# A change to a kernel

A Trainium2 kernel in raw Bass. Each change is traced through the code before it is run; then its result is given, and at the end why.

## The inputs

From the reference program:

~~~python
D_MODEL = 1024
BATCH = 1
SEQ = 256
DEPTH = 1
MEM_LEN = 256
D_CONV = D_MODEL
CONV_KERNEL = 31
D_SHORT = D_MODEL
SHORT_KERNEL = 3
D_POOL = D_MODEL
POOL_WINDOWS = (2, 4, 8, 16)
N_POOL_GROUPS = 4
POOL_GROUP = D_POOL // N_POOL_GROUPS
N_BRANCHES = 3
D_IN_PROJ = 2 * D_CONV + 3 * D_SHORT + D_POOL + N_BRANCHES * D_MODEL
N_XHEADS = 4
XHEAD_DIM = D_MODEL // N_XHEADS
N_EXPERTS = 32
TOP_K = 4
D_EXPERT = D_MODEL
SWIGLU_LIMIT = 7.0
SWIGLU_ALPHA = 1.702
EXPERT_BLOCK = 128
DEEPNORM_ALPHA = float((2 * DEPTH) ** 0.25)
DEEPNORM_BETA = float((8 * DEPTH) ** -0.25)
LN_EPS = 1e-5
DEPTH_2 = 2
HEAD_DIM = 64
N_SB_HEADS = 8
N_MOBA_HEADS = 8
N_ATT_HEADS = N_SB_HEADS + N_MOBA_HEADS
ATT_W = N_ATT_HEADS * HEAD_DIM
SB_QBLOCK = 128
MOBA_BLOCK = 256
MOBA_TOPK = 3
MOBA_QBLOCK = 32
N_RET_HEADS = 4
RET_DK = D_MODEL // N_RET_HEADS
RET_DV = 2 * RET_DK
RET_QK_W = N_RET_HEADS * RET_DK
RET_V_W = N_RET_HEADS * RET_DV
RET_CHUNK = 128
D_FF = -(-8 * D_MODEL // 768) * 256
def setup_inputs(seed=0):
    out = dict(first_inputs(seed))
    for name, value in second_inputs(seed + 1).items():
        if name != "x":
            out[name + "_2"] = value
    return out
def setup_inputs(seed=0):
    import zlib
    import numpy as np
    out = dict(_drawn_inputs(seed))
    spreads = {}
    factors = {'mem_ln_g': 4.962,
     'mem_ln_b': 2.891,
     'ln_a_b': 4.214,
     'b_a_out': 3.791,
     'b_gu': 8.0,
     'b_down': 8.0,
     'ret_gn_2': 2.883}
    for name, (base, spread) in spreads.items():
        noise = np.random.default_rng([zlib.crc32(name.encode()), seed]).standard_normal(out[name].shape)
        drawn = base * np.exp(spread * noise) if base else spread * noise
        out[name] = __import__('jax').numpy.asarray(drawn.astype(out[name].dtype))
    for name, factor in factors.items():
        out[name] = (out[name] * factor).astype(out[name].dtype)
    return out
~~~

## The kernel

This version passes the check below. Parts that the changes do not touch are left out, as marked.

~~~python
from contextlib import ExitStack
import concourse.bass as bass
import numpy as np
from concourse import mybir
F32 = mybir.dt.float32
F32R = mybir.dt.float32r
I32 = mybir.dt.int32
U32 = mybir.dt.uint32
ALU = mybir.AluOpType
ACT = mybir.ActivationFunctionType
AX_X = mybir.AxisListType.X
P = 128
# ... lines 13 to 15 left out
TT = T // P
COLS = 512
RING = 4
HIGHS = 3
ERING = 6
HALF = COLS // 2
# ... lines 22 to 27 left out
CAP = 64
# ... lines 29 to 43 left out
for _name, _n in PARAMS:
    PCOL[_name] = NPARAM
    NPARAM += _n
ROWS = ["ln1_g", "ln1_b", "ln2_g", "ln2_b", "ln3_g", "ln3_b", "final_norm_2"]
CONST1 = [("ident", P), ("later", P), ("before", P), ("slot", P), ("band", len(WINDOWS) * BAND), ("router_b", NEXP)]
CONST2 = [("ret_cos", T), ("ret_sin", T), ("rope_cos", T), ("rope_sin", T), ("swap", P), ("strict", P), ("causal", P)]
C1, NC1, C2, NC2 = {}, 0, {}, 0
for _name, _n in CONST1:
    C1[_name] = NC1
    NC1 += _n
for _name, _n in CONST2:
    C2[_name] = NC2
    NC2 += _n
class Tile:
    def __init__(self, parts):
        self.parts = parts
        self.freed = []
class Block:
    pass
class Unit:
    pass
class Plan:
    def __init__(self):
        self.tiles = []
        self.units = []
        self.groups = 0
        self.products = 0
        self.done = {}
        self.unit_of = {}
        self.loaded = [0] * RING
        self.stops = []
    def tile(self, parts):
# ... lines 76 to 82 stand in the diff
    def stop(self):
        self.stops.append(len(self.units) - 1)
    def block(self, parts, rows=D, token=False):
        b = Block()
        b.kc = rows // P
        b.groups = [self.groups, self.groups + 1]
        self.groups += 2
        b.units = []
        for k0 in range(0, rows, D):
            k1 = min(k0 + D, rows)
            cut, at = [], 0
            for w, c0, n in parts:
                cut.append((w[k0:k1, c0:c0 + n], at, (k1 - k0) // P))
                at += n
            t = self.tile(cut)
            for j in range(2):
                u = Unit()
                u.n, u.tile, u.j, u.token = len(self.units), t, j, token
                u.kc = (k1 - k0) // P // (2 if token else 1)
                u.k_in = j * u.kc if token else 0
                u.k0 = k0 // P + u.k_in
                self.products += 2 if token else 1
                u.done = self.products
                self.units.append(u)
                b.units.append(u)
            t.freed = [("mm_done", self.products)]
        for j, g in enumerate(b.groups):
            last = b.units[-1] if token else b.units[-2 + j]
            self.done[g], self.unit_of[g] = last.done - (1 - j if token else 0), last.n
        return b
    def turn(self):
        b = Block()
# ... lines 115 to 120 left out
def build_program(nc, a, consts1, consts2, decay, params, rows, out):
    with ExitStack() as ctx:
# ... lines 123 to 125 left out
        def sem(name):
            if name not in sems:
                sems[name] = ctx.enter_context(nc.semaphore(name))
            return sems[name]
# ... lines 130 to 139 left out
        w_high = [alias(f"w_high{i}", [P, DC, HALF], ring_at + RING * slot_bytes + i * slot_bytes // 2) for i in range(2)]
        w_high.append(sb("w_high2", [P, DC, HALF], F32R))
# ... lines 142 to 184 left out
        plan = Plan()
# ... lines 186 to 222 left out
        xk, xv, mix = [], [], []
        def plan_values(i):
            xv.append(plan.block([(a["w_xv"][0], 512 * i, 512)], token=True))
# ... lines 226 to 232 left out
        for i in range(2):
            mix.append(plan.block([(a["w_mix_out"][0], 512 * i, 512)], token=True))
# ... lines 235 to 244 left out
        N1, PRODUCTS1, UNITS1 = len(plan.tiles), plan.products, len(plan.units)
# ... lines 246 to 297 left out
        loaded = [sem(f"loaded{i}") for i in range(RING)]
# ... lines 299 to 304 left out
        def at(t):
            return ring[t.slot]
        def ahead(g):
            u = plan.unit_of[g]
            return min([u + HIGHS - 1] + [stop for stop in plan.stops if stop >= u])
        def raw_part(u):
            if u.token:
                return at(u.tile)[:, u.k_in:u.k_in + u.kc, :]
            return at(u.tile)[:, 0:u.kc, u.j * HALF:(u.j + 1) * HALF]
        def low_part(u):
            if u.token:
                return ring_low[u.tile.slot][:, u.k_in:u.k_in + u.kc, :]
            return ring_low[u.tile.slot][:, 0:u.kc, u.j * HALF:(u.j + 1) * HALF]
        def high_part(u):
            high = w_high[u.n % HIGHS]
            if u.token:
                return high[:, :, :].rearrange("p c n -> p (c n)").rearrange("p (k n) -> p k n", n=COLS)[:, 0:u.kc, :]
            return high[:, 0:u.kc, :]
        def wait_evac(eng, g):
            eng.wait_ge(evac[g % BANKS], g // BANKS + 1)
        def wait_evac_all(eng, blocks):
            gs = [g for b in blocks for g in b.groups]
# ... lines 327 to 422 left out
        s_m = split("mix", m_sum, split_big(2), split_big(7))
# ... lines 424 to 432 left out
        def units_of(*blocks):
            return [u.n for b in blocks for u in b.units]
# ... lines 435 to 439 left out
                self.n = Norm.count = Norm.count + 1
                if centre:
                    Norm.centred += 1
                self.c = Norm.centred if centre else None
        def cols(name):
            return lambda c: pc(name, c)
        n_conv = Norm(conv, sq, conv, cols("ln_a_g"), cols("ln_a_b"), mean_w, 0)
        def mcol(layer, j):
            return lambda c: mod[:, 48 * layer + DC * j + c:48 * layer + DC * j + c + 1]
        def scol(k):
            return lambda c: gscale[:, DC * k + c:DC * k + c + 1]
        t_mem = Turn(turn_mem, mem_tok, cols("mem_ln_g"), cols("mem_ln_b"), memT)
        t_1 = Turn(turn_1, tokens(8), cols("ln1_g"), cols("ln1_b"), x1T)
        t_2 = Turn(turn_2, tokens(8), cols("ln2_g"), cols("ln2_b"), x2T)
        inv_diag = [k1("before"), k1("slot")]
        t_h = [Turn(turn_h[k], x_tok, scol(k), mcol(k // 2, 3 * (k % 2)), big(6), inv_diag) for k in range(4)]
        def turned_part(t, i, h):
            g = t.block.groups[2 * i + h]
            return g, [(t.dst[:, 4 * h + k, P * i:P * (i + 1)], bank[g % BANKS][:, P * k:P * (k + 1)], 4 * h + k)
                       for k in range(4)]
        block = ctx.enter_context(nc.Block())
        @block.sync
        def _(sp):
            sp.dma_start(xT[:, 0:4, :], a["xT"][0:512, :].rearrange("(c p) t -> p c t", p=P)).then_inc(sem("x_in"), 16)
            sp.dma_start(xT[:, 4:8, :], a["xT"][512:D, :].rearrange("(c p) t -> p c t", p=P)).then_inc(sem("x_in"), 16)
            def load_tile(t):
                if t.n >= RING and not N1 <= t.n < N1 + RING:
                    for name, value in plan.tiles[t.n - RING].freed:
                        sp.wait_ge(sem(name), value)
                for w, at_col, kc in t.parts:
                    if w is None:
                        sp.dma_start(ring[t.slot][:, :, 0:256],
# ... lines 472 to 478 stand in the diff
                load_tile(t)
            sp.dma_start(mem_tok, a["mem"].rearrange("(i p) f -> p i f", p=P)).then_inc(sem("mem_in"), 16)
# ... lines 481 to 487 stand in the diff
                    sp.wait_ge(sem("x_scores"), XHEADS)
                    sp.dma_start(rows_2, rows[:, 2 * D:4 * D]).then_inc(sem("rows_in"), 16)
                load_tile(t)
            def gu_tile(e, k):
                src = a["w_gu"][0][e, 2 * P * k:2 * P * (k + 1), :]
                sp.dma_start(gu_ring[k], src.rearrange("(p k) n -> p k n", p=P)).then_inc(mloaded[k], 16)
            def down_tile(e, k):
                src = a["w_down"][0][e, 4 * P * k:4 * P * (k + 1), :]
                sp.dma_start(down_ring[k], src.rearrange("(p k) n -> p k n", p=P)).then_inc(mloaded[4 + k], 16)
            final = {n % RING: n for n in range(N1)}
            for k in sorted(final, key=final.get) + list(range(RING, ERING)):
                if final.get(k) == xo[0].units[0].tile.n:
                    sp.wait_ge(sem("x_split"), s_attn[2])
                    sp.dma_start(rw, a["router_w"][0].rearrange("(k p) e -> p k e", p=P)).then_inc(sem("router_in"), 16)
                    sp.dma_start(bdown[0:NEXP, :], a["b_down"][0]).then_inc(sem("router_in"), 16)
                if k < RING:
                    for name, value in plan.tiles[final[k]].freed:
                        sp.wait_ge(sem(name), value)
                else:
                    sp.wait_ge(sem("mm_done"), PRODUCTS1)
                if k < RING:
                    gu_tile(0, k)
                else:
                    down_tile(0, k - RING)
            sp.wait_ge(sem("h_tok"), 2)
            sp.dma_start(rows_3, rows[:, 4 * D:6 * D]).then_inc(sem("rows_in"), 16)
            sp.dma_start(c2[:, 0:NC2], consts2).then_inc(sem("c2_in"), 16)
            sp.dma_start(dec, decay.rearrange("p (h t) -> p h t", h=RH)).then_inc(sem("c2_in"), 16)
            sp.wait_ge(sem("rounds_ready"), 1)
            n = sp.value_load(nrounds[0:1, 0:1], min_val=1, max_val=T // CAP)
            for k in range(RING):
                sp.wait_ge(m_tile[k], 1)
# ... lines 520 to 524 left out
                    gu_tile((e + 2) % NEXP, k)
                for k in range(2):
                    sp.wait_ge(m_tile[RING + k], e + 1)
                    down_tile((e + 1) % NEXP, k)
            for k in range(2):
                sp.wait_ge(m_tile[RING + k], rest + 1)
                down_tile(NEXP - 1, k)
            for t in plan.tiles[N1:]:
                if t.n < N1 + RING:
                    sp.wait_ge(m_tile[t.slot], n * NEXP)
                if t.n == down[1][0].units[0].tile.n:
                    sp.wait_ge(sem("ret_split"), RH)
                    sp.dma_start(row_end, rows[:, 6 * D:7 * D]).then_inc(sem("rows_in"), 16)
                load_tile(t)
            for i in range(TT):
                for o in range(2):
                    sp.wait_ge(sem("out_ready"), 2 * i + o + 1)
                    sp.dma_start(out[i * P:(i + 1) * P, 512 * o:512 * (o + 1)],
                                 out_tok[:, i, 512 * o:512 * (o + 1)]).then_inc(sem("out_stored"), 16)
            sp.wait_ge(sem("out_stored"), 32 * TT)
        @block.tensor
        def _(pe):
            def open_group(g):
                if g >= BANKS:
                    pe.wait_ge(evac[g % BANKS], g // BANKS)
                return bank[g % BANKS]
            def arrived(t):
                pe.wait_ge(loaded[t.slot], t.loaded)
            def split_ready(name):
                first, pieces = splits[name][0:2]
                pe.wait_ge(sem("x_split"), first + pieces - pieces // 2 + pieces // 4)
            def feature(b, x, units=(0, 1, 2, 3, 4, 5), turned=None):
# ... lines 557 to 563 stand in the diff
                        for arrival, parts in (("x_high", ((high, x[0]), (low, x[0]))), ("x_split", ((high, x[1]),))):
                            for k in range(u.kc):
                                if k % 4 == 0:
                                    pe.wait_ge(sem(arrival), first + 3 + k // 4)
                                for n, (w, xs) in enumerate(parts):
                                    pe.matmul(acc_bank[:, 0:T], w[:, k, 0:P], xs[:, k, :],
                                              start=k + n == 0 and arrival == "x_high",
                                              stop=k == b.kc - 1 and arrival == "x_split", skip_group_check=True)
# ... lines 572 to 577 stand in the diff
                                mm = pe.matmul(acc_bank[:, ch * T:(ch + 1) * T], w[:, k, ch * P:(ch + 1) * P],
                                               xs[:, kk, :], start=kk + ch + n == 0, stop=kk == b.kc - 1 and n == 2,
                                               skip_group_check=True)
                    mm.then_inc(sem("mm_done"), 1)
            def token(b, x, ready=None, units=(0, 1, 2, 3, 4, 5)):
                for u in [b.units[i] for i in units if i < len(b.units)]:
                    high, low = high_part(u), low_part(u)
                    for i, g in enumerate(b.groups):
                        acc_bank = open_group(g) if u.k0 == 0 else bank[g % BANKS]
                        if i == 0:
                            pe.wait_ge(sem("w_low"), u.n + 1)
                        for k in range(u.kc):
                            kk = u.k0 + k
                            if i == 0 and kk == b.kc // 2 and x[2]:
                                pe.wait_ge(sem("x_split"), x[2])
                            if i == 0 and ready is not None:
                                name, before, chunks = ready
                                pe.wait_ge(sem(name), before + kk // chunks + 1)
                            for n, (xs, w) in enumerate(((x[0], high), (x[0], low), (x[1], high))):
                                mm = pe.matmul(acc_bank[:, :], xs[:, kk, i * P:(i + 1) * P], w[:, k, :],
                                               start=kk + n == 0, stop=kk == b.kc - 1 and n == 2)
                        mm.then_inc(sem("mm_done"), 1)
            def turn(t):
                for i in range(TT):
                    pe.wait_ge(sem("tok_ready"), TT * t.n + i + 1)
                    for h in range(2):
                        turned = open_group(t.block.groups[2 * i + h])
                        for k in range(4):
                            c = 4 * h + k
                            x, dst = t.src[:, i, c * P:(c + 1) * P], turned[:, k * P:(k + 1) * P]
                            if t.scale:
                                mm = pe.matmul(dst, x, t.scale[i], start=True, stop=True)
# ... lines 610 to 694 left out
            feature(xk[1], s_mem, units=(0,))
            norm_var(n_conv)
            ada_reduce(2)
            feature(xk[1], s_mem, units=(1,))
            ada_product(3)
            token(xv[0], s_mem)
# ... lines 701 to 707 left out
            split_ready("mix")
            token(mix[0], s_m)
            ada_reduce(5)
            token(mix[1], s_m)
# ... lines 712 to 715 left out
            token(xv[1], s_mem)
# ... lines 717 to 720 left out
            wait_evac_all(pe, xk + xv + xq)
# ... lines 722 to 823 left out
            def take_expert(it, ahead=True):
                pe.wait_ge(sem("m_xgT"), it + 1)
                expert_gate_up(it, (0, 1))
                if ahead:
# ... lines 828 to 830 left out
                if ahead:
# ... lines 832 to 917 left out
            def rope_swap(n):
                X, blocks = ((q2, aq), (kk2, ak))[n // 2]
                wait_evac(pe, blocks[1].groups[n % 2])
# ... lines 921 to 963 left out
            token(av[0], s_h[0], units=(0,))
            sb_scores(2)
            sb_scores(3)
            token(av[0], s_h[0], units=(1,))
            ada_product(12)
            feature(aq[1], s_h[0], units=(0,))
# ... lines 970 to 973 left out
            feature(aq[1], s_h[0], units=(1,))
# ... lines 975 to 977 left out
            feature(ak[1], s_h[0], units=(0,))
# ... lines 979 to 983 left out
            feature(ak[1], s_h[0], units=(1,))
# ... lines 985 to 987 left out
            token(av[1], s_h[0], units=(0,))
# ... lines 989 to 991 left out
            token(av[1], s_h[0], units=(1,))
# ... lines 993 to 1059 left out
                            mm = pe.transpose(dst[:, ch * T + i * P:ch * T + (i + 1) * P], ret_x[:, i, f:f + P], ident)
                    mm.then_inc(sem("mm_done"), 1)
            token(rv[0], s_h[2])
            token(rv[1], s_h[2])
            pe.wait_ge(sem("ret_rot"), 2)
            for h in range(RH):
                ret_scores(h)
            token(rv[2], s_h[2])
            ret_out(0)
            token(rv[3], s_h[2], units=(0,))
            ret_out(1)
            token(rv[3], s_h[2], units=(1,))
            ret_out(2)
            feature(rg[0], s_h[2], units=(0,))
            ret_out(3)
            feature(rg[0], s_h[2], units=(1,))
            ret_turned(0)
            for h in range(1, RH):
                feature(rg[h], s_h[2])
                ret_turned(h)
            token(ro[0], ret_split, ("ret_split", 0, 4))
            gate_rows(2)
            token(ro[1], ret_split, ("ret_split", 0, 4))
            feed_forward(1)
        @block.scalar
        def _(act):
            steps = [0]
            def link(ins):
                steps[0] += 1
                ins.then_inc(sem("act_step"), 1)
                act.wait_ge(sem("act_step"), steps[0])
            highs = [0]
# ... lines 1092 to 1097 stand in the diff
                    nc.scalar.activation(high_part(u), raw_part(u), ACT.Copy).then_inc(sem("w_high"), 1)
                    highs[0] += 1
            def split_high(name, turned=None, which=None):
                first, pieces, src, high, _ = splits[name]
                if first:
                    act.wait_ge(sem("x_split"), first)
                for k in which or range(pieces):
                    if turned:
                        wait_evac(act, turned.groups[k])
                    nc.scalar.activation(piece(high, k, pieces), piece(src, k, pieces), ACT.Copy).then_inc(sem("x_high"), 1)
            def complete(g):
                if g in plan.unit_of:
                    high_until(ahead(g))
                act.wait_ge(sem("mm_done"), plan.done[g])
            def group(g, op):
                complete(g)
                for ch in range(2):
                    ins = op(ch, bank[g % BANKS][:, ch * T:(ch + 1) * T])
                ins.then_inc(evac[g % BANKS], 1)
            def copy_group(g, dst):
                complete(g)
                nc.scalar.activation(dst, bank[g % BANKS][:, :], ACT.Copy).then_inc(evac[g % BANKS], 1)
            stds = [0]
            def root(i, eps_col):
                stds[0] += 1
                act.wait_ge(sem("spread"), i + 1 + spreads[0])
                nc.scalar.activation(inv[:, i:i + 1], moments[:, i, 1:2], ACT.Sqrt,
                                     bias=eps[:, eps_col:eps_col + 1]).then_inc(sem("std"), 1)
                spreads[0] += 2 * i
            spreads, adds = [0], [0]
            def sum_squares(i, o=None):
                adds[0] += 1
# ... lines 1130 to 1144 left out
            def turn_out(t, i):
                g, parts = turned_part(t, i, 0)
                act.wait_ge(sem("mm_done"), plan.done[g])
                for dst, ps, c in parts:
# ... lines 1149 to 1160 left out
            def first_squares(blocks):
                high_until(ahead(blocks[0].groups[1]))
# ... lines 1163 to 1165 left out
            def gate_row_in(n):
                for o in range(2):
                    act.wait_ge(sem("gate_mm"), 2 * n + o + 1)
                    nc.scalar.activation(gate_row[:, 512 * o:512 * (o + 1)], bank[4 + o][:, :],
                                         ACT.Copy).then_inc(sem("gate_row"), 1)
            def copy_features(blocks, dst):
                for i, b in enumerate(blocks):
                    for j, g in enumerate(b.groups):
                        copy_group(g, dst[:, 4 * i + 2 * j:4 * i + 2 * j + 2, :].rearrange("p c t -> p (c t)"))
            def highs_behind(blocks):
                for b in blocks:
                    for g in b.groups:
                        high_until(ahead(g))
            def copy_tokens(blocks, dst):
                for i, b in enumerate(blocks):
                    for j, g in enumerate(b.groups):
                        copy_group(g, dst[:, j, 512 * i:512 * i + 512])
            def norm_square(n, blocks=None):
                if n.c:
                    act.wait_ge(sem("ln_cen"), n.c)
                for i, c in enumerate(halves(n.src)):
                    if blocks:
                        wait_evac_all(act, blocks[i:i + 1])
# ... lines 1189 to 1194 left out
            def ada_take(i):
# ... lines 1196 to 1198 left out
                nc.scalar.activation(ada_acc[i % 2], ada_bank(i)[:, :], ACT.Copy).then_inc(sem("ada_taken"), 1)
# ... lines 1200 to 1202 left out
            high_until(1)
# ... lines 1204 to 1211 left out
            high_until(units_of(cv[0])[1])
# ... lines 1213 to 1216 left out
            high_until(units_of(pi[0])[1])
# ... lines 1218 to 1223 left out
            high_until(units_of(branch_gate["c", 0])[1])
# ... lines 1225 to 1241 left out
            high_until(units_of(branch_gate["b", 0])[1])
            branch_gates("b", 1, 0, D, sg)
            highs_behind([branch_out["b", 0]])
            high_until(units_of(branch_gate["b", 1])[1])
            ada_take(0)
            branch_gates("b", 1, 1, D, sg)
            highs_behind([branch_out["b", 1]])
            for i in range(TT):
                root(i, 0)
            high_until(units_of(branch_gate["a", 0])[1])
            ada_take(1)
            branch_gates("a", 2, 0, 0, sg_a)
            high_until(units_of(branch_gate["a", 1])[1])
            for i in range(TT):
                turn_out(t_mem, i)
            act.wait_ge(sem("mm_done"), plan.done[turn_mem.groups[3]])
            split_high("mem", turn_mem)
            branch_gates("a", 2, 1, 0, sg_a)
            high_until(units_of(xk[0])[1])
            copy_features(xk[:1], kT)
            norm_square(n_conv)
            ada_take(2)
            high_until(units_of(xv[0])[1])
            norm_std(n_conv)
            for i, chunks in enumerate(halves(conv)):
                act.wait_ge(sem("ln_out"), 2 * n_conv.n - 1 + i)
                for c in range(chunks.start, chunks.stop):
                    ins = nc.scalar.activation(conv[:, c, :], conv[:, c, :], ACT.Silu, bias=n_conv.b(c), scale=n_conv.g(c))
                ins.then_inc(sem("silu_a"), 1)
            for i in range(2):
                act.wait_ge(sem("silu_a"), i + 1)
                split_high("conv", which=(i,))
            copy_features(xk[1:], kT[:, 4:8, :])
            ada_take(3)
            copy_tokens(xv[:1], v_tok)
            highs_behind([branch_out["a", 0], branch_out["a", 1]])
            high_until(units_of(mix[0])[1])
            ada_take(4)
            for i in range(2):
# ... lines 1281 to 1294 stand in the diff
            copy_features(xq, qT)
            high_until(units_of(xo[0])[1])
            for h in range(XHEADS):
                act.wait_ge(sem("x_max"), h + 1)
                for i in range(TT):
                    ins = nc.scalar.activation(half(prob[h])[:, i, :], bank[h][:, i * T:(i + 1) * T], ACT.Exp,
                                               bias=xneg[:, 2 * h + i:2 * h + i + 1], scale=XD ** -0.5,
                                               accum_out=xsum[:, 2 * h + i:2 * h + i + 1])
                ins.then_inc(sem("x_exp"), 1)
            ada_take(8)
            for h in range(XHEADS + 1):
                if h < XHEADS:
                    act.wait_ge(sem("x_turned"), h + 1)
                    nc.scalar.activation(pT[h], bank[h][:, :], ACT.Copy).then_inc(sem("x_pT"), 1)
                if h > 0:
                    act.wait_ge(sem("x_out"), h)
                    nc.scalar.activation(attn[:, 2 * h - 2:2 * h, :].rearrange("p c t -> p (c t)"), bank[h - 1][:, :],
                                         ACT.Copy).then_inc(sem("x_oT"), 1)
            act.wait_ge(sem("x_oT"), XHEADS)
            split_high("attn")
            ada_take(9)
            high_until(units_of(xo[1])[1])
            ready_roots()
            for i in range(TT):
                root(i, 0)
            turn_out(t_2, 0)
            ada_take(10)
            turn_out(t_2, 1)
            ada_take(11)
            act.wait_ge(sem("r_top"), 1)
            for i in range(TT):
                ins = nc.scalar.activation(ex[:, i, :], lg[:, i, :], ACT.Exp, bias=negm[:, i:i + 1])
            ins.then_inc(sem("r_exp"), 1)
            def rows_in(it):
                act.wait_ge(sem("m_gather"), it + 1)
                nc.scalar.activation(xg_s, bank[4][:, :], ACT.Copy).then_inc(sem("m_xg"), 1)
            def inputs_in(it):
                act.wait_ge(sem("m_xturn"), it + 1)
                nc.scalar.activation(xgT.rearrange("p h c j -> p c h j"),
                                     bank[6][:, :].rearrange("p (c h j) -> p c h j", c=4, h=2),
                                     ACT.Copy).then_inc(sem("m_xgT"), 1)
            def halves_in(it):
                act.wait_ge(m_tile[RING - 1], it + 1)
                for b in range(2):
                    nc.scalar.activation(gu_s[b], bank[b][:, :], ACT.Copy).then_inc(sem("m_gus"), 1)
# ... lines 1340 to 1345 left out
            def gates_in(e):
                act.wait_ge(sem("m_gturn"), e + 1)
                nc.scalar.activation(GT, bank[5][:, 0:T], ACT.Copy).then_inc(sem("m_gt"), 1)
            def outputs_in(e):
                act.wait_ge(m_tile[ERING - 1], e + 1)
                nc.scalar.activation(y_s, bank[7][:, :], ACT.Copy).then_inc(sem("m_ys"), 1)
# ... lines 1352 to 1354 left out
            nc.scalar.activation(gateT[0:NEXP, :], bank[7][0:NEXP, 0:T], ACT.Copy).then_inc(sem("r_gateT_in"), 1)
# ... lines 1356 to 1374 left out
            high_until(units_of(aq[0])[0])
            outputs_in(rest + 1)
            ready_roots()
            high_until(units_of(aq[0])[1])
            for i in range(TT):
                root(i, 0)
            turn_rms(t_h[0], "h0", True)
            def feed_forward(layer):
                turn_rms(t_h[2 * layer + 1], ("h1", "h3")[layer])
                for i, b in enumerate(gate_up[layer]):
# ... lines 1385 to 1390 left out
                    if i == 0:
                        high_until(ahead(b.groups[1]))
# ... lines 1393 to 1396 left out
            def sb_copy(p):
                act.wait_ge(sem("a_z"), p + 1)
                nc.scalar.activation(a_z[p], heads2[p % 2], ACT.Copy, scale=HD ** -0.5).then_inc(sem("a_zs"), 1)
# ... lines 1400 to 1408 left out
            def sb_in(k):
                act.wait_ge(sem("a_o"), 2 * k + 2)
                nc.scalar.activation(attn2[:, 2 * k:2 * k + 2, :].rearrange("p c t -> p (c t)"),
                                     bank[a_outs[k] % BANKS][:, :], ACT.Copy).then_inc(evac[a_outs[k] % BANKS], 1)
# ... lines 1413 to 1421 left out
            def soft_turned(m):
# ... lines 1423 to 1425 left out
                nc.scalar.activation(soft_t[m % 2], heads2[1], ACT.Copy).then_inc(sem("b_pT"), 1)
            def soft_in(k):
                act.wait_ge(sem("b_o"), 2 * k + 2)
                nc.scalar.activation(attn2[:, 4 + 2 * k:6 + 2 * k, :].rearrange("p c t -> p (c t)"),
                                     bank[b_outs[k] % BANKS][:, :], ACT.Copy).then_inc(evac[b_outs[k] % BANKS], 1)
# ... lines 1431 to 1434 left out
            high_until(units_of(aq[1])[0])
# ... lines 1436 to 1439 left out
            high_until(units_of(aq[1])[1])
# ... lines 1441 to 1446 left out
            high_until(units_of(ak[1])[0])
# ... lines 1448 to 1477 left out
            high_until(units_of(ao[0])[0])
# ... lines 1479 to 1482 left out
            high_until(units_of(ao[0])[1])
            gate_row_in(0)
            first_squares(ao)
            high_until(units_of(gate_up[0][0])[1])
            feed_forward(0)
            first_squares(down[0])
            high_until(units_of(rq[0])[1])
# ... lines 1490 to 1507 left out
            def ret_high(h):
                act.wait_ge(sem("ret_gated"), h + 1)
                nc.scalar.activation(ret_split[0][:, 4 * h:4 * h + 4, :], ret_g[:, 4 * h:4 * h + 4, :],
                                     ACT.Copy).then_inc(sem("ret_high"), 1)
# ... lines 1512 to 1515 left out
            high_until(units_of(rg[0])[0])
# ... lines 1517 to 1520 left out
            gn_normalise(1)
            gn_root(2)
            high_until(units_of(rg[1])[0])
            gn_normalise(2)
            ret_silu(0, 0)
            gn_root(3)
            high_until(units_of(rg[1])[1])
            gn_normalise(3)
            ret_silu(0, 1)
            ret_high(0)
            for h in range(1, RH):
                for j in range(2):
                    ret_silu(h, j)
                ret_high(h)
            high_until(units_of(ro[0])[-1])
            gate_row_in(2)
            first_squares(ro)
            high_until(units_of(gate_up[1][0])[1])
            feed_forward(1)
            first_squares(down[1])
            high_until(len(plan.units) - 1)
            for i in range(TT):
                sum_squares(i, 1)
                rms_root(i)
        @block.vector
        def _(dve):
            steps = [0]
            def link(ins):
                steps[0] += 1
                ins.then_inc(sem("dve_step"), 1)
                dve.wait_ge(sem("dve_step"), steps[0])
            V = nc.vector
            lows = [0]
# ... lines 1554 to 1559 stand in the diff
            def split_low(name, which=None):
                first, pieces, src, high, low = splits[name]
                for k in which or range(pieces):
                    dve.wait_ge(sem("x_high"), first + k + 1)
                    V.tensor_tensor(piece(low, k, pieces), piece(src, k, pieces), piece(high, k, pieces).bitcast(F32),
                                    ALU.subtract).then_inc(sem("x_split"), 1)
            def bcast(b, n):
                return b.rearrange("p (o t) -> p o t", o=1).to_broadcast([P, n, T])
            def norm_centre(n):
                dve.wait_ge(sem("ln_mean"), n.c)
                V.tensor_tensor(n.src, n.src, bcast(bank[4][:, 0:T], DC), ALU.subtract).then_inc(sem("ln_cen"), 1)
                dve.wait_ge(sem("ln_cen"), n.c)
            def norm_finish(n, affine=True):
                dve.wait_ge(sem("ln_std"), n.n)
                link(V.reciprocal(rstd[:, :], rstd[:, :]))
                mid = n.src if n.c else n.dst
                for i, half_chunks in enumerate(halves(mid)):
                    src, m = n.src[:, half_chunks, :], mid[:, half_chunks, :]
                    ins = V.tensor_tensor(m, src, bcast(rstd[:, :], DC // 2), ALU.mult)
                    if affine:
                        link(ins)
                        for c in range(half_chunks.start, half_chunks.stop):
                            if n.b:
                                ins = V.tensor_scalar(n.dst[:, c, :], mid[:, c, :], n.g(c), n.b(c), ALU.mult, ALU.add)
                            else:
                                ins = V.tensor_scalar(n.dst[:, c, :], mid[:, c, :], n.g(c), None, ALU.mult)
                    ins.then_inc(sem("ln_out"), 1)
                dve.wait_ge(sem("ln_out"), 2 * n.n)
            taps = [0, 0]
            def conv_until(n):
                while taps[0] < n:
                    m = taps[0]
                    pair, tap, c = m // (2 * TAPS_A), m % (2 * TAPS_A) // 2, 2 * (m // (2 * TAPS_A)) + m % 2
# ... lines 1593 to 1610 left out
                        dve.wait_ge(sem("cvb_step"), DC * (tap - 1) + c + 1)
                        V.scalar_tensor_tensor(out=conv_b[:, c, :], in0=cv_pad[:, c, tap:tap + T],
                                               scalar=pc("conv_b_w", tap * DC + c), in1=conv_b[:, c, :], op0=ALU.mult,
                                               op1=ALU.add).then_inc(sem("cvb_step"), 1)
                    taps[1] += 1
            def measure(i, b, src):
                V.bn_stats(stats[:, i, b, :], src[:, i, 512 * b:512 * (b + 1)]).then_inc(sem("measured"), 1)
                measures[0] += 1
            measures = [0]
            spreads, inverses = [0], [0]
            def spread(i):
                dve.wait_ge(sem("measured"), measures[0])
                V.bn_aggr(moments[:, i, :], stats[:, i, :, :].rearrange("p b s -> p (b s)")).then_inc(sem("spread"), 1)
                spreads[0] += 1
            def invert(i):
                inverses[0] += 1
                dve.wait_ge(sem("std"), inverses[0])
                link(V.reciprocal(inv[:, i:i + 1], inv[:, i:i + 1]))
            def normalise(dst, i, src):
                invert(i)
                dve.wait_ge(sem("spread"), spreads[0])
                return V.tensor_scalar(dst[:, i, :], src[:, i, :], moments[:, i, 0:1], inv[:, i:i + 1],
                                       ALU.subtract, ALU.mult)
            def scale_diag(t, i):
                invert(i)
                V.tensor_scalar(t.scale[i], ident, inv[:, i:i + 1], None, ALU.mult).then_inc(sem("tok_ready"), 1)
            def turn_out(t, i):
                g, parts = turned_part(t, i, 1)
                dve.wait_ge(sem("mm_done"), plan.done[g])
                for dst, ps, c in parts:
                    ins = V.tensor_scalar(dst, ps, t.g(c), t.b(c), ALU.mult, ALU.add)
                ins.then_inc(evac[g % BANKS], 1)
# ... lines 1643 to 1649 stand in the diff
                        measure(i, o, x_tok)
                        if o:
                            spread(i)
                            normalise(t.src, i, x_tok).then_inc(sem("tok_ready"), 1)
                turn_out(t, 0)
            def affine(i, src, row, dst, scale=None):
                sl = src[:, i, :]
                g, b = row[:, 0:D], row[:, D:2 * D]
                if scale is None:
                    link(V.tensor_tensor(dst[:, i, :], sl, g, ALU.mult))
                    return V.tensor_tensor(dst[:, i, :], dst[:, i, :], b, ALU.add)
                link(V.scalar_tensor_tensor(out=dst[:, i, :], in0=sl, scalar=scale, in1=g, op0=ALU.mult, op1=ALU.mult))
                return V.scalar_tensor_tensor(out=dst[:, i, :], in0=b, scalar=scale, in1=dst[:, i, :], op0=ALU.mult,
                                              op1=ALU.add)
            V.memset(ones[:, :], 1.0).then_inc(sem("consts_set"), 1)
            V.memset(mean_w[:, :], 1.0 / D).then_inc(sem("consts_set"), 1)
            V.memset(eps[:, 0:1], LN_EPS)
            V.memset(eps[:, 1:2], RMS_EPS)
            V.memset(eps[:, 2:3], GN_EPS).then_inc(sem("consts_set"), 1)
            V.memset(silu_c[:, :], 0.0).then_inc(sem("silu_zero"), 1)
            split_low("x")
            dve.wait_ge(sem("par_in"), 16)
            for i, b in enumerate(glu):
                g = b.groups[1]
                low_until(2 * i + 2)
                wait_evac(dve, b.groups[0])
                dve.wait_ge(sem("mm_done"), plan.done[g])
                for ch in range(2):
                    ins = V.scalar_tensor_tensor(out=a_pad[:, 2 * i + ch, TAPS_A - 1:],
                                                 in0=bank[g % BANKS][:, ch * T:(ch + 1) * T],
                                                 scalar=pc("b_in", 2 * i + ch),
                                                 in1=sg[i % 2][:, ch * T:(ch + 1) * T], op0=ALU.add, op1=ALU.mult)
# ... lines 1682 to 1795 left out
            low_until(units_of(mix[0])[0])
            split_low("mix")
            low_until(units_of(mix[0])[1])
            dve.wait_ge(sem("x_tok_in"), 16)
            add_tokens(t_1, mix, lambda o, ps: V.scalar_tensor_tensor(out=o, in0=o, scalar=ALPHA, in1=ps, op0=ALU.mult,
                                                                      op1=ALU.add))
            low_until(units_of(xv[1])[0])
            turn_out(t_1, 1)
            split_low("x1")
            low_until(units_of(xv[1])[1])
# ... lines 1806 to 1841 left out
            slot = k1("slot")
            def select(it):
                for i in range(TT):
                    ins = V.tensor_scalar(Ssel[i], slot[:, 0:CAP], pos_of[:, i, bass.ds(it, 1)], None, ALU.is_equal)
# ... lines 1846 to 1858 left out
            for k in range(TOPK):
                for i in range(TT):
                    if k == 0:
                        ins = V.tensor_scalar(mask[:, i, :], k1("slot", NEXP), idxf[:, i, 0:1], None, ALU.is_equal)
                    else:
                        ins = V.scalar_tensor_tensor(out=mask[:, i, :], in0=k1("slot", NEXP),
# ... lines 1865 to 1908 left out
            def select_gated(it):
                for i in range(TT):
                    ins = V.tensor_scalar(Gsel[i], slot, pos_of[:, i, bass.ds(it, 1)], gate_of[:, i, bass.ds(it, 1)],
# ... lines 1912 to 1966 left out
            for i in range(TT):
                dve.wait_ge(sem("spread"), spreads[0])
                link(V.scalar_tensor_tensor(out=acc[:, i, :], in0=acc[:, i, :], scalar=moments[:, i, 0:1], in1=g3,
                                            op0=ALU.subtract, op1=ALU.mult))
# ... lines 1971 to 1991 left out
            def sb_logs(p):
                dve.wait_ge(sem("a_ln"), p + 1)
                link(V.scalar_tensor_tensor(out=a_e[p], in0=a_z[p], scalar=0.0, in1=a_e[p], op0=ALU.max, op1=ALU.add))
                link(V.tensor_tensor(a_z[p], a_z[p], a_e[p], ALU.subtract))
                V.tensor_tensor(diag(a_e[p]), diag(a_e[p]), masks("strict"), ALU.mult).then_inc(sem("a_L"), 1)
            def sb_less(p):
                dve.wait_ge(sem("a_after"), p + 1)
                V.tensor_tensor(a_z[p], a_z[p], heads2[p % 2], ALU.subtract).then_inc(sem("a_t"), 1)
# ... lines 2000 to 2086 left out
            def add_gated(n, blocks, then):
                for o, b in enumerate(blocks):
                    for i, g in enumerate(b.groups):
                        low_until(max(plan.unit_of[g], ahead(g) - o))
# ... lines 2091 to 2109 left out
            def feed_forward(layer):
                low_until(units_of(gate_up[layer][0])[1])
                gate_diags(2 * layer + 1, layer, 5, ("h1", "h3")[layer])
                for i, b in enumerate(gate_up[layer]):
                    g = b.groups[1]
                    low_until(ahead(g))
# ... lines 2116 to 2122 left out
                    V.tensor_tensor(low, half(ff_h[i % 2]), high.bitcast(F32),
                                    ALU.subtract).then_inc(sem("ff_hidden"), 1)
# ... lines 2125 to 2145 left out
            for n_, (X, blocks) in enumerate(((q2, rq), (kk2, rk))):
                low_until(units_of(blocks[-1])[1] + 2)
                wait_evac_all(dve, blocks)
# ... lines 2149 to 2155 left out
                link(V.tensor_tensor(x1, x1, rot_t[0], ALU.subtract))
# ... lines 2157 to 2183 left out
            for h in range(RH):
# ... lines 2185 to 2199 left out
                V.tensor_tensor(ret_split[1][:, heads, :], ret_g[:, heads, :], ret_split[0][:, heads, :].bitcast(F32),
                                ALU.subtract).then_inc(sem("ret_split"), 1)
# ... lines 2202 to 2216 left out
def _constants():
    i = np.arange(P)
    t = np.arange(T)
    one = {
# ... lines 2221 to 2223 left out
        "slot": np.tile(np.arange(CAP), (P, 2)),
# ... lines 2225 to 2270 left out
~~~

## The check

Each version is built for the chip and then run in the instruction-level simulator with its race detector on. The run must end, and the outputs must be finite and agree with the reference within bounds. A version can fail by a data race, a semaphore race, a deadlock, NaN or inf, wrong values, a read of memory that it has not written, or a refusal by the build. The simulator fills memory that was never written with NaN and refuses most reads of bytes that still belong to an earlier tile.

## Change 1, to the kernel above

~~~diff
--- before.py
+++ after.py
@@ -76,7 +76,7 @@
         t = Tile(parts)
         t.n = len(self.tiles)
         t.slot = t.n % RING
-        self.loaded[t.slot] += 16 * len(parts)
+        self.loaded[t.slot] += 16 * len(parts) - (0 if t.n else 16)
         t.loaded = self.loaded[t.slot]
         self.tiles.append(t)
         return t
@@ -472,7 +472,8 @@
                                      a["pool_w"][0].rearrange("g (k p) n -> p (g k) n", p=P)).then_inc(loaded[t.slot], 16)
                     else:
                         sp.dma_start(ring[t.slot][:, 0:kc, at_col:at_col + w.shape[1]],
-                                     w.rearrange("(k p) n -> p k n", p=P)).then_inc(loaded[t.slot], 16)
+                                     w.rearrange("(k p) n -> p k n", p=P)).then_inc(
+                                         sem("first_cols") if t.n + at_col == 0 else loaded[t.slot], 16)
             load_tile(plan.tiles[0])
             sp.dma_start(par[:, :], params).then_inc(sem("par_in"), 16)
             for t in plan.tiles[1:4]:
@@ -481,7 +482,7 @@
             sp.dma_start(x_tok, a["x"].rearrange("(i p) f -> p i f", p=P)).then_inc(sem("x_tok_in"), 16)
             sp.dma_start(c1[:, :], consts1).then_inc(sem("c1_in"), 16)
             for t in plan.tiles[4:N1]:
-                if t.n == xv[1].units[0].tile.n:
+                if t.n == xv[1].units[0].tile.n + 1:
                     sp.wait_ge(sem("mixed"), 12)
                     sp.dma_start(rows_1, rows[:, 0:2 * D]).then_inc(sem("rows_in"), 16)
                 if t.n == xo[1].units[0].tile.n:
@@ -557,7 +558,7 @@
                 for u in [b.units[i] for i in units if i < len(b.units)]:
                     g = b.groups[u.j]
                     acc_bank = open_group(g) if u.k0 == 0 else bank[g % BANKS]
-                    pe.wait_ge(sem("w_low"), u.n + 1)
+                    pe.wait_ge(sem("w_low" if u.n else "first_low"), u.n + 1)
                     high, low = high_part(u), low_part(u)
                     if turned and u is b.units[0]:
                         first, pieces = splits[turned][0:2]
@@ -572,6 +573,8 @@
                     for ch in range(1 if turned and u is b.units[0] else 0, 2):
                         for k in range(u.kc):
                             kk = u.k0 + k
+                            if u.n == 0 and ch == 0 and k == 4:
+                                pe.wait_ge(sem("w_low"), 1)
                             if ch == 0 and u.j == 0 and kk == b.kc // 2 and x[2]:
                                 pe.wait_ge(sem("x_split"), x[2])
                             for n, (w, xs) in enumerate(((high, x[0]), (high, x[1]), (low, x[0]))):
@@ -1092,6 +1095,14 @@
             def high_until(n):
                 while highs[0] <= n:
                     u = plan.units[highs[0]]
+                    if u.n == 0:
+                        act.wait_ge(sem("first_cols"), 16)
+                        nc.scalar.activation(high_part(u)[:, 0:4, :], raw_part(u)[:, 0:4, :],
+                                             ACT.Copy).then_inc(sem("first_high"), 1)
+                        nc.scalar.activation(high_part(u)[:, 4:8, :], raw_part(u)[:, 4:8, :],
+                                             ACT.Copy).then_inc(sem("w_high"), 1)
+                        highs[0] += 1
+                        continue
                     act.wait_ge(loaded[u.tile.slot], u.tile.loaded)
                     if u.n >= HIGHS:
                         act.wait_ge(sem("mm_done"), plan.units[u.n - HIGHS].done)
@@ -1281,14 +1292,15 @@
                 act.wait_ge(sem("mixed"), 10 + 2 * i)
                 split_high("mix", which=(i,))
             ada_take(5)
-            high_until(units_of(xv[1])[1])
             ready_roots()
-            for i in range(TT):
-                root(i, 0)
+            root(0, 0)
+            high_until(units_of(xv[1])[0])
+            root(1, 0)
             turn_out(t_1, 0)
             ada_take(6)
             split_high("x1", turn_1, (0, 1))
             turn_out(t_1, 1)
+            high_until(units_of(xv[1])[1])
             split_high("x1", turn_1, (2, 3))
             ada_take(7)
             copy_tokens(xv[1:], v_tok[:, :, 512:1024])
@@ -1554,6 +1566,15 @@
             def low_until(n):
                 while lows[0] <= n:
                     u = plan.units[lows[0]]
+                    if u.n == 0:
+                        dve.wait_ge(sem("first_high"), 1)
+                        V.tensor_tensor(low_part(u)[:, 0:4, :], raw_part(u)[:, 0:4, :],
+                                        high_part(u)[:, 0:4, :].bitcast(F32), ALU.subtract).then_inc(sem("first_low"), 1)
+                        dve.wait_ge(sem("w_high"), 1)
+                        V.tensor_tensor(low_part(u)[:, 4:8, :], raw_part(u)[:, 4:8, :],
+                                        high_part(u)[:, 4:8, :].bitcast(F32), ALU.subtract).then_inc(sem("w_low"), 1)
+                        lows[0] += 1
+                        continue
                     dve.wait_ge(sem("w_high"), u.n + 1)
                     V.tensor_tensor(low_part(u), raw_part(u), high_part(u).bitcast(F32), ALU.subtract).then_inc(sem("w_low"), 1)
                     lows[0] += 1
@@ -1643,7 +1664,7 @@
             def add_tokens(t, blocks, op):
                 for o, b in enumerate(blocks):
                     for i, g in enumerate(b.groups):
-                        low_until(ahead(g))
+                        low_until(max(plan.unit_of[g], ahead(g) - 2 * o))
                         dve.wait_ge(sem("mm_done"), plan.done[g])
                         op(x_tok[:, i, 512 * o:512 * (o + 1)], bank[g % BANKS][:, :]).then_inc(evac[g % BANKS], 1)
                         wait_evac(dve, g)
~~~

### Trace

1. The hunks in diff order.
- `Plan.tile`: tile 0 adds 16 less to `loaded[0]`.
- `load_tile`: the part with `t.n + at_col == 0` increments new semaphore `first_cols`.
- SP: the `rows_1` load and its `mixed` wait move one tile later, behind tile `xv[1]`.
- PE `feature`: unit 0 waits on `first_low`, then on `w_low` at `ch == 0`, `k == 4`.
- ACT `high_until`: unit 0 is made in two halves, incrementing `first_high` and `w_high`.
- ACT at t_1: `high_until(units_of(xv[1])[1])` leaves its place before the roots; `root(0, 0)` now comes first, then unit 0 of `xv[1]`, `root(1, 0)`, and later unit 1.
- DVE `low_until`: unit 0 is made in two halves.
- DVE `add_tokens`: the bound becomes `max(plan.unit_of[g], ahead(g) - 2 * o)`.

2. Counts for tile 0. The `glu` consumer uses groups[0] as the gate and groups[1] as the value, so tile 0 has two parts, at columns 0 and 256. `loaded[0]` becomes 32 - 16 = 16, and only the part at 256 increments it. Unit 0 reads `0:256` behind `first_cols >= 16`; unit 1 reads `256:512` behind `loaded[0] >= 16`. Tile 4 continues from 16, and its load waits for tile 0's `freed` product count. `first_cols` gets exactly one +16, and the Trainium skill (DMA) says that only the full 16 means landed. The sums agree.

3. Halves of unit 0: does any reader get ahead of its writer? ACT writes chunks 0:4 (`first_high`), then 4:8 (`w_high` = 1). DVE waits `first_high >= 1`, writes low 0:4 (`first_low`), waits `w_high >= 1`, then writes low 4:8 (`w_low` = 1). PE waits `first_low >= 1` for k = 0..3, and at k = 4 waits `w_low >= 1` before the first product there. ch = 1 comes after that wait. The raw read on DVE is behind ACT's `first_cols` wait by way of `first_high`. Unit 1 still expects `w_high >= 2` and `w_low >= 2`, and both counters went up once for unit 0. Shapes are `[128, 4, 256]` on both sides, in SBUF, with the same dtypes as the whole-unit form. Nothing is loose here.

4. `rows_1`: does the later load block its consumer? SP now issues tile `xv[1]` first, waiting only for the tile four back to be freed, then waits `mixed >= 12`. That wait is already met by the time mix is split. The write to `rows_1` only gets later, behind the same wait, and `rows_2` still follows at `xo[1]`. The DVE lines that read `rows_1` are left out; nothing printed turns the delay into a cycle.

5. ACT around t_1. Number the units of `mix[0]` as m and m+1. `mix` blocks are appended in a loop and PE runs `token(mix[0], s_m)`, `ada_reduce(5)`, `token(mix[1], s_m)`, so `mix[1]` holds m+2 and m+3, and `xv[1]`, the next weight block in the printed PE lines, holds m+4 and m+5. Which printed call makes highs m+2 and m+3?

6. Before the hunk, ACT runs `highs_behind([branch_out["a", 0], branch_out["a", 1]])`. `ahead` is at most `u + HIGHS - 1` = u + 2, and the last unit of `branch_out["a", 1]` is m-1 if it directly precedes mix, giving m+1. Then `high_until(units_of(mix[0])[1])` gives m+1 again. After it come `ada_take(4)`, two rounds of `mixed` wait plus `split_high("mix", ...)`, and `ada_take(5)`. `split_high` is printed in full and makes no weight highs. So `highs[0]` stands at m+2: units up to m+1 exist. In the old text the next line, `high_until(units_of(xv[1])[1])`, made m+2, m+3, m+4 and m+5. It was the call that served `mix[1]` too.

7. The new text goes from `ada_take(5)` to `ready_roots()` and `root(0, 0)`. `root` does `act.wait_ge(sem("spread"), i + 1 + spreads[0])` before anything else, so ACT stops until DVE has published the spread of row block 0 for t_1.

8. Who raises that spread? DVE `add_tokens(t_1, mix, ...)`. For o = 0 it calls `low_until(max(unit_of, ahead(g)))`. Both groups of a token block name its last unit, m+1, so `ahead` is m+3 unless a stop cuts it. `low_until(m+3)` waits `w_high >= m+4`; ACT has supplied m+2. If a stop caps this bound, DVE continues to o = 1, where `unit_of[g]` is m+3, and `low_until` needs at least that unit. The new `- 2 * o` lowers m+5 to m+3 and no further. `spread(i)` runs only under `if o:`, after `mm_done` for a `mix[1]` group.

9. PE side: `token(mix[1], s_m)` at i = 0 waits `w_low >= m+3` and then `w_low >= m+4`. Those lows come from DVE, which needs `w_high` for m+2 and m+3. No other engine increments `w_high` in the printed code.

10. The cycle is therefore: ACT waits for `spread`; `spread` needs the products of `mix[1]`; these need lows m+2 and m+3; lows need highs m+2 and m+3; highs come from `high_until(units_of(xv[1])[0])`, which follows `root(0, 0)` in ACT's program. ACT's queue is strict FIFO by the Trainium skill's TensorE page, and its waits are taken in program order, so the later call cannot slip ahead.

11. Could a hidden body break the cycle? The middle lines of `ada_take` and the body of `ready_roots` are left out. Elsewhere each is used beside explicit `high_until` calls (`ada_take(9)` then `high_until(units_of(xo[1])[1])`, and `ready_roots()` then `high_until(units_of(aq[0])[1])`), and the printed end of `ada_take` only copies a bank. Nothing printed makes highs in either.

12. Remaining places: unit 1 of `xv[1]` is made after `turn_out(t_1, 1)` on ACT, while DVE asks for it only after `split_low("x1")`. That needs x1 highs 2 and 3, which come next on ACT, so this part has no cycle of its own.

13. Weighing: the split first tile is well ordered, and the moved row load is harmless. The removed `high_until` took the highs of `mix[1]` with it, and the first root now waits on work that needs them. The wait cannot be met on any schedule, so the forecast is a stop of ACT, DVE and PE at `mix[1]`, with the left-out helper bodies as the only reservation.

Verdict before the run: it deadlocks (chance of passing: 12 in 100).

### Result

The version deadlocked.

~~~text
DeadlockException: Deadlock detected!
simulate(): machine quiescent with 51 timeline(s) still parked — deadlock:
  core 0 I-11694: parked on SemWait { wait: SyncWait { sync_type: semaphore, id: 202, ant_name: Some("w_high"), wait_mode: sem_ge_imm, wait_value: Some(53), wait_reg: None }, receive_overhead_ns: 7 }
  core 0 I-13237: parked on SemWait { wait: SyncWait { sync_type: semaphore, id: 96, ant_name: Some("barrier_Pool_Activation_PE_DVE_SP_gather"), wait_mode: sem_ge_imm, wait_value: Some(4), wait_reg: None }, receive_overhead_ns: 8 }
  core 0 I-148: parked on SemWait { wait: SyncWait { sync_type: semaphore, id: 126, ant_name: Some("mm_done"), wait_mode: sem_ge_imm, wait_value: Some(72), wait_reg: None }, receive_overhead_ns: 0 }
[cut]
~~~

## Trying a fix

Step 10 found this cycle. `w_high` at 53 fits step 9's m+3, with `mix[1]` likely beginning at unit 52; `mm_done` at 72 is likely SP awaiting a tile's release. The list is cut. ACT must make `mix[1]`'s highs before `root(0, 0)`; `xv[1]` may stay split.

~~~diff
--- before.py
+++ after.py
@@ -1293,4 +1293,5 @@
                 split_high("mix", which=(i,))
             ada_take(5)
+            high_until(units_of(mix[1])[1])
             ready_roots()
             root(0, 0)
~~~

The added call makes units m+2 and m+3, waiting only for products of units m-1 and m, which precede `mix[1]` and need no root. Unit m+4 then waits for m+1, and m+5 for m+2, both finished by their places. Counts do not change. The remaining risk is a second fault behind this one: a left-out line relying on an earlier `xv[1]` high, the moved `rows_1` load, or the split unit 0. The printed waits order all three, so a pass is likely. Chance of passing: 88 in 100.

The patched version passed the check.

The run confirms that ACT's added call ends the deadlock; it was not run on a chip. The patch cures the fault and gives up none of the change. The 72 and the start at unit 52 are guesses at left-out lines. "waiting only for products" omits `act.wait_ge(loaded[u.tile.slot], u.tile.loaded)`. "The printed waits order all three" goes too far: the readers of `rows_1` are left out, and so is any line that relied on an earlier `xv[1]` high. No run tested the other hunks alone.

## Why change 1 failed

The rule comes from the code: a wait whose only remaining incrementer stands later on a queue blocked by that wait's consequences never ends. Before the change, `high_until(units_of(xv[1])[1])` stood before the roots; its loop starts at `highs[0]`, so it also produced the highs of `mix[1]`. The semaphores are real, so a chip would hang too (not run).

The trace in hindsight. The forecast was right, and steps 6 to 10 decided it. Step 8 gives the final wait of `low_until(m+3)`, m+4; its loop parks first at m+3, on the high of unit m+2. The adjacency in steps 5 and 6 of `branch_out["a", 1]`, mix and `xv[1]` rests on left-out lines. Step 11's doubt about `ada_take` and `ready_roots` is settled: the version deadlocked with both in place, and the patched version, which adds only the call for `mix[1]`, passes, so neither supplied those highs in time.

To carry over. When a call that advances a shared counter up to some unit is moved behind a wait, list every earlier unit it also produced, and check whether the wait's producer needs any of them.
